# A change to a kernel

A Trainium2 kernel in raw Bass. Each change is traced through the code before it is run; then its result is given, and at the end why.

## The inputs

From the reference program:

~~~python
D_MODEL = 2048
BATCH = 1
SEQ = 256
DEPTH = 1
HEAD_DIM = 128
A_Q_HEADS = 8
A_KV_HEADS = 2
A_GROUP = A_Q_HEADS // A_KV_HEADS
WINDOW = 128
A_BLOCK = 128
B_HEADS = 8
GRID_W = 64
WIN_H = 8
WIN_W = 16
Q_COL_BLOCK = 16
K_COL_SPAN = Q_COL_BLOCK + WIN_W
D_FF = 5632
CONV_W = 3
ROPE_THETA = 10000.0
EPS = 1e-6
NEG = -1e30
A_Q_DIM = A_Q_HEADS * HEAD_DIM
A_KV_DIM = A_KV_HEADS * HEAD_DIM
B_DIM = B_HEADS * HEAD_DIM
IN_SPLITS = [A_Q_DIM, A_KV_DIM, A_KV_DIM, B_DIM, B_DIM, B_DIM, D_MODEL, D_MODEL]
IN_COLS = sum(IN_SPLITS)
NSA_HEADS = 8
NSA_KV_GROUPS = 2
NSA_HG = NSA_HEADS // NSA_KV_GROUPS
NSA_DK = 128
NSA_WIDTH = NSA_HEADS * NSA_DK
KV_W = NSA_KV_GROUPS * NSA_DK
CMP_BLOCK = 32
CMP_STRIDE = 16
SEL_BLOCK = 64
SEL_TOPN = 16
WINDOW_2 = 512
Q_BLOCK = 128
FORCE = 1e4
NEG_2 = -1e30
RET_HEADS = 4
RET_DK = 256
RET_DV = 256
RET_WIDTH = RET_HEADS * RET_DV
RET_CHUNK = 128
ROPE_BASE = 10000.0
GN_EPS = 1e-6
MIX_WIDTH = NSA_WIDTH + RET_WIDTH
T5_BUCKETS = 32
def setup_inputs(seed=0):
    out = dict(first_inputs(seed))
    for name, value in second_inputs(seed + 1).items():
        if name != "x":
            out[name + "_2"] = value
    return out
def setup_inputs(seed=0):
    import zlib
    import numpy as np
    out = dict(_drawn_inputs(seed))
    spreads = {}
    factors = {'norm_mix': 7.425,
     'a_q_norm': 8.0,
     'a_k_norm': 8.0,
     'a_sink': 8.0,
     'b_q_norm': 8.0,
     'b_k_norm': 8.0,
     'b_rpb': 3.307,
     'conv_b': 40.488,
     'cmp_pe_k_2': 64.0,
     'cmp_b1_k_2': 200.0,
     'cmp_b1_v_2': 200.0,
     'norm_ffn': 8.0,
     'norm_mix_pre_2': 4.097,
     'cmp_w1_k_2': 4.323,
     'cmp_w2_k_2': 4.268,
     'cmp_pe_v_2': 38.485,
     't5_bias_2': 7.441,
     'norm_mix_post_2': 51.546,
     'norm_mlp_pre_2': 39.886,
     'norm_mlp_post_2': 53.074}
    for name, (base, spread) in spreads.items():
        noise = np.random.default_rng([zlib.crc32(name.encode()), seed]).standard_normal(out[name].shape)
        drawn = base * np.exp(spread * noise) if base else spread * noise
        out[name] = __import__('jax').numpy.asarray(drawn.astype(out[name].dtype))
    for name, factor in factors.items():
        out[name] = (out[name] * factor).astype(out[name].dtype)
    return out
~~~

## The kernel

This version passes the check below. Parts that the changes do not touch are left out, as marked.

~~~python
import math
import numpy as np
import concourse.bass as bass
from concourse import mybir
F32 = mybir.dt.float32
F32R = mybir.dt.float32r
ACT = mybir.ActivationFunctionType
ALU = mybir.AluOpType
AX = mybir.AxisListType
P = 128
SEQ = 256
NT = SEQ // P
D = 2048
KC = D // P
# ... lines 15 to 18 left out
HD = 128
SCALE = 1.0 / math.sqrt(HD)
COLS = 512
RAW_SLOTS = 4
SPLIT_SLOTS = 4
AHEAD = 3
# ... lines 25 to 30 stand in the diff
NCMP, CMP_BLOCK, CMP_STRIDE = 15, 32, 16
UP1_PASSES = [(0, 4), (4, 4), (8, 3)]
# ... lines 33 to 46 left out
S_IN2 = _s
# ... lines 48 to 61 left out
R_IN2 = R_DOWN1[-1] + 4
# ... lines 63 to 67 left out
T_MIX1, T_MERGE, T_FFN1, T_MIX2, T_RETO, T_MLP2 = 0, 8, 16, 24, 32, 36
Q_GAIN = {"mix1": 0, "ffn1": 16, "mix2": 32, "mlp2": 48}
Q_BQ, Q_BK = 64, 65
Q_CONVW = 66
Q_CONVB = Q_CONVW + 3 * 88
Q_B1K = Q_CONVB + 88
Q_B1V = Q_B1K + 1
Q_PEK = Q_B1V + 1
Q_PEV = Q_PEK + CMP_BLOCK
Q_COLS = Q_PEV + CMP_BLOCK
FREE = 2
# ... lines 79 to 81 left out
        self.eng, self.sem, self.n, self.past = eng, sem, 0, 0
# ... lines 83 to 87 left out
    def link(self, ins):
        self.n += 1
        ins.then_inc(self.sem, 1)
        self.eng.wait_ge(self.sem, self.past + self.n)
# ... lines 92 to 121 left out
    c["cmp_mask"] = tiles(np.where(ok, 0.0, NEG).astype(f))
    c["cmp_seen"] = tiles(ok.astype(f))
# ... lines 124 to 132 left out
def pack_columns(a):
# ... lines 134 to 136 left out
    parts = [cols(a["norm_mix"]), cols(a["norm_ffn"]), cols(a["norm_mix_pre_2"]), cols(a["norm_mlp_pre_2"]),
             cols(a["b_q_norm"]), cols(a["b_k_norm"]), conv, cols(a["conv_b"]),
# ... lines 139 to 145 stand in the diff
    def at(name, shape, kb, dt=F32):
        return nc.alloc_sbuf_tensor_at(name, shape, dt, offset=int(base + kb * KB))
    x_rows = at("x_rows", [P, NT, D], 0)
    ot = at("ot", [P, KC, SEQ], 0)
# ... lines 150 to 152 left out
    ha = at("ha", [P, KC, 2, SEQ], 80, F32R)
# ... lines 154 to 164 left out
    bias = [at(f"bias{i}", [P, NT, SEQ], 190 + 2 * i) for i in range(2)]
    qk_t = [at(f"qk_t{i}", [P, 2, SEQ], 194 + 2 * i) for i in range(2)]
# ... lines 167 to 171 left out
    rows = at("rows", [P, NT, D], 148)
# ... lines 173 to 179 left out
    proj2 = at("proj2", [P, IN2_BLOCKS, NT, COLS], 148)
    ret = at("ret", [P, RET_BLOCKS, NT, COLS], 112)
    w1 = at("w1", [P, 2, CMP_BLOCK, HD], 112)
    w_gate = at("w_gate", [P, KC, N_GATES], 144)
    w_gate_h = at("w_gate_h", [P, KC, N_GATES], 145.5, F32R)
    w_gate_l = at("w_gate_l", [P, KC, N_GATES], 186, F32R)
    mix_t = at("mix_t", [P, 8, SEQ], 168)
    w2 = at("w2", [P, 2, HD], 176)
    cmp_bias = at("cmp_bias", [P, 8, NT, NCMP], 177)
    cmp_mask = at("cmp_mask", [P, NT, NCMP], 178)
    cmp_seen = at("cmp_seen", [P, NT, NCMP], 178.25)
    t5_tab = at("t5_tab", [T5_BUCKETS, 8], 178.5)
    gate24 = at("gate24", [P, NT, N_GATES], 178.75)
# ... lines 193 to 203 stand in the diff
    cmp_s = at("cmp_s", [P, 8, NT, NCMP], 144)
    cmp_p = at("cmp_p", [P, 8, NT, NCMP], 145)
    cmp_m = at("cmp_m", [P, 8, NT], 146)
    cmp_n = at("cmp_n", [P, 8, NT], 146.25)
    cmp_pt = at("cmp_pt", [NCMP, 8, SEQ], 180)
# ... lines 209 to 217 left out
    ident = at("ident", [P, P], small)
    par = at("par", [P, Q_COLS], small + 0.5)
# ... lines 220 to 237 left out
    psum = nc.alloc_psum_tensor("psum", [P, 8, COLS], F32)
    names = """
# ... lines 240 to 242 left out
      norm_ss norm_rs norm_rows tr_full tr_hi tr_lo
      an_ss an_rs a_ready bn_ss bn_rs bn_ok
      bias_ok at_qk at_qksb at_sc at_s at_nm at_p at_pn at_pt at_ptsb at_o at_osb
# ... lines 246 to 253 stand in the diff
    """.split()
    sem = {n: nc.alloc_semaphore(n) for n in names}
# ... lines 256 to 261 stand in the diff
    for h in range(8):
        heads.append(("band", h, proj, (h // 4, h % 4 * HD), (2, h // 4 * HD), (2, 256 + h // 4 * HD)))
    for h in range(8):
        heads.append(("near", h, proj, (3 + h // 4, h % 4 * HD), (5 + h // 4, h % 4 * HD),
# ... lines 266 to 269 left out
    N1, NH = 16, len(heads)
    def outs_before(n):
        return n if n <= N1 else N1 + (n - N1) // 2
    QK_BANK, SC_BANK, PT_BANK, O_BANK = 4, 5, 6, 7
# ... lines 274 to 276 left out
    def _(sp):
        def view(name):
            return a[name].rearrange("o (k p) n -> p (o k) n", p=P)
        def weight_load(u, i, src):
            if u >= RAW_SLOTS:
                sp.wait_ge(lo_done, 2 * (u - RAW_SLOTS) + 2 + 8 * i)
            sp.dma_start(raw[u % RAW_SLOTS][:], src).then_inc(raw_in[u % RAW_SLOTS], 16)
        def column_blocks(step, name, k0, groups, col, n):
            w = view(name)
            if groups == 4:
                with sp.Fori(0, n) as i:
                    for j in range(4):
                        weight_load(step // 2 + j, i, w[:, k0 + 4 * j:k0 + 4 * j + 4,
                                                        bass.ds(i * COLS + col, COLS)])
            else:
                for b in range(n):
                    for j in range(groups):
                        weight_load(step // 2 + groups * b + j, 0,
                                    w[:, k0 + 4 * j:k0 + 4 * j + 4, col + b * COLS:col + (b + 1) * COLS])
        sp.dma_start(x_rows[:], a["x"].rearrange("o (t p) n -> p (o t) n", p=P)).then_inc(sem["x_in"], 16)
        sp.dma_start(ident[:], a["ident"]).then_inc(sem["ident_in"], 16)
# ... lines 298 to 337 left out
        for (j0, n), su, sd in zip(UP1_PASSES, S_UP1, S_DOWN1):
            with sp.Fori(0, n) as i:
                for j in range(8):
                    col = (j // 4) * DFF1 + j0 * COLS
                    u = su // 2 + j
                    sp.wait_ge(lo_done, 2 * (u - RAW_SLOTS) + 2 + 16 * i)
                    sp.dma_start(raw[u % RAW_SLOTS][:], wu[:, 4 * (j % 4):4 * (j % 4) + 4,
# ... lines 345 to 351 stand in the diff
        sp.dma_start(t5_tab[:], a["t5_bias_2"]).then_inc(sem["t5_in"], 16)
        sp.dma_start(t5_up[:], a["t5_up"]).then_inc(sem["t5_in"], 16)
# ... lines 354 to 378 stand in the diff
        t5_bias(0)
        t5_bias(1)
# ... lines 381 to 409 left out
        chain = Chain(pool, sem["pool_chain"])
# ... lines 411 to 446 left out
    def _(act):
        chain = Chain(act, sem["act_chain"])
        def ahead(step, i=0, m=0):
            q = step + AHEAD
            act.wait_ge(raw_in[q // 2 % RAW_SLOTS], 16 * (q // 8 + 1) + 16 * m * i)
            if q >= SPLIT_SLOTS:
                act.wait_ge(mm_done, q - SPLIT_SLOTS + 1 + 8 * m * i)
            act.activation(wh[q % SPLIT_SLOTS][:], raw[q // 2 % RAW_SLOTS][:, 2 * (q % 2):2 * (q % 2) + 2, :],
                           ACT.Copy).then_inc(hi_done, 1)
        def row_blocks(step0, g0, n, per, evac, last=False, extra=None):
            if per != 8 or last or extra:
                for b in range(n):
                    for j in range(per):
                        if step0 + per * b + j + AHEAD < N_STEPS:
                            ahead(step0 + per * b + j)
                        if extra and b == 0:
                            extra(j)
                    evac(b, g0 + b, step0 + per * (b + 1), 0, 0)
                return
            if n % 2:
                for j in range(8):
                    ahead(step0 + j)
                evac(0, g0, step0 + 8, 0, 0)
            with act.Fori(0, n // 2) as i:
                for b in (n % 2, n % 2 + 1):
                    for j in range(8):
                        ahead(step0 + 8 * b + j, i, 2)
                    evac(b, g0 + b, step0 + 8 * (b + 1), i, 2)
        def copy_rows(dst):
            def evac(b, g, end, i, m):
                act.wait_ge(mm_done, end + 8 * m * i)
                act.activation(dst[:, b + m * i, :, :], psum[:, 2 * (g % 2):2 * (g % 2) + 2, :],
                               ACT.Copy).then_inc(row_free, 1)
            return evac
        def no_evac(b, g, end, i, m):
            pass
        def norm_sums(n, src, ready, value, done=None):
# ... lines 484 to 488 left out
        def transposed_hi(dst, fill0, chunk0, gain):
            for f in range(8):
                F = fill0 + f
                act.wait_ge(sem["tr_full"], F + 1)
                for c in range(2):
                    ins = act.activation(dst[:, 2 * f + c, 0, :], psum[:, 4 + F % 4, 256 * c:256 * c + 256],
# ... lines 495 to 501 stand in the diff
                    act.wait_ge(sem["at_sc"], n - 1)
                if heads[n][0] == "near":
                    for i, g in enumerate((Q_BQ, Q_BK)):
                        ins = act.activation(qk_t[n % 2][:, i, :], psum[:, QK_BANK, 256 * i:256 * i + 256],
# ... lines 506 to 509 left out
                ins.then_inc(sem["at_qksb"], 1)
            n = k - 1
            if j == 1 and n >= first[0]:
# ... lines 513 to 515 left out
                act.activation(prob_t[n % 2][:], psum[:, PT_BANK, :].rearrange("p (a b) -> p a b", a=2),
                               ACT.Copy).then_inc(sem["at_ptsb"], 1)
# ... lines 518 to 577 left out
        def up1_stage(p, j, v, pair, i):
# ... lines 579 to 593 left out
            if j == 4 and v == 1:
                act.wait_ge(sem["act_ready"], pair + 1)
                act.activation(hb[:, bass.ds(4 * i, 4), 0, :], act_f[:], ACT.Copy).then_inc(sem["hb_hi"], 1)
        for p, (j0, n) in enumerate(UP1_PASSES):
# ... lines 598 to 611 left out
                    if n < 4 or stage == j:
                        up1_stage(p, stage, 1, j0 + n - 1, n - 1)
# ... lines 614 to 653 stand in the diff
        for j in range(4):
            head_stage(j, NH, NH)
        act.wait_ge(mm_done, S_OUT2)
# ... lines 657 to 660 left out
        act.wait_ge(row_free, FREE + R_RET + RET_BLOCKS)
# ... lines 662 to 710 left out
    def _(dve):
        chain = Chain(dve, sem["dve_chain"])
        def ahead(step, i=0, m=0):
            q = step + AHEAD
            dve.wait_ge(hi_done, q + 1 + 8 * m * i)
            dve.tensor_tensor(wl[q % SPLIT_SLOTS][:], raw[q // 2 % RAW_SLOTS][:, 2 * (q % 2):2 * (q % 2) + 2, :],
                              wh[q % SPLIT_SLOTS][:].bitcast(F32), ALU.subtract).then_inc(lo_done, 1)
        def row_blocks(step0, g0, n, per, evac, last=False, extra=None):
# ... lines 719 to 752 left out
                ins.then_inc(sem["tr_lo"], 1)
# ... lines 754 to 756 left out
                              dst[:, :, 0, :].bitcast(F32), ALU.subtract).then_inc(sem["tr_lo"], 1)
# ... lines 758 to 824 left out
        for i, (b, t, kind, nh) in enumerate(pieces):
# ... lines 826 to 879 left out
        def add_rows(dst, add=True):
# ... lines 881 to 892 left out
        def up1_stage(p, j, v, pair, i):
# ... lines 894 to 913 left out
            if j == 5 and v == 1:
                dve.wait_ge(sem["hb_hi"], pair + 1)
# ... lines 916 to 918 left out
        for p, (j0, n) in enumerate(UP1_PASSES):
# ... lines 920 to 933 left out
                    if n < 4 or stage == j:
                        up1_stage(p, stage, 1, j0 + n - 1, n - 1)
# ... lines 936 to 985 stand in the diff
        for c in range(2):
            dve.wait_ge(sem["ot_hi"], 4 + c + 1)
            dve.tensor_tensor(ha[:, 4 * c:4 * c + 4, 1, :], mix_t[:, 4 * c:4 * c + 4, :],
                              ha[:, 4 * c:4 * c + 4, 0, :].bitcast(F32), ALU.subtract).then_inc(sem["ot_lo"], 1)
        dve.wait_ge(sem["rtab_in"], 48)
        dve.wait_ge(row_free, FREE + R_RET + RET_BLOCKS)
        for blk in range(4):
            for t in range(NT):
# ... lines 994 to 1002 left out
                dve.tensor_tensor(x2, rt[2][:], rt[3][:], ALU.add).then_inc(sem["rope_ok"], 1)
# ... lines 1004 to 1063 left out
    def _(pe):
        def rows_step(q, i, m, src, chunks, g, first, last):
            pe.wait_ge(lo_done, q + 1 + 8 * m * i)
            s = q % SPLIT_SLOTS
            for c in range(2):
                for t in range(NT):
                    acc = psum[:, 2 * (g % 2) + t, :]
                    hi = src[:, chunks[c], 0, t * P:(t + 1) * P]
                    lo = src[:, chunks[c], 1, t * P:(t + 1) * P]
                    pe.matmul(acc, hi, wh[s][:, c, :], start=first and c == 0, stop=False)
                    pe.matmul(acc, hi, wl[s][:, c, :], start=False, stop=False)
                    ins = pe.matmul(acc, lo, wh[s][:, c, :], start=False, stop=last and c == 1)
            ins.then_inc(mm_done, 1)
        def row_blocks(step0, g0, n, per, src, ready=None):
            def one(b, g, q0, i, m):
                pe.wait_ge(row_free, g + 1 + m * i)
                for j in range(per):
                    if ready:
                        ready(j)
                    rows_step(q0 + j, i, m, src, (2 * j, 2 * j + 1), g, j == 0, j == per - 1)
            if per != 8:
                for b in range(n):
                    one(b, g0 + b, step0 + per * b, 0, 0)
                return
            if n % 2:
                one(0, g0, step0, 0, 0)
            with pe.Fori(0, n // 2) as i:
                for b in (n % 2, n % 2 + 1):
                    one(b, g0 + b, step0 + 8 * b, i, 2)
        def channel_step(q, i, m, v, j):
            pe.wait_ge(lo_done, q + 1 + 8 * m * i)
            s = q % SPLIT_SLOTS
            for c in range(2):
                k = 2 * j + c
                both = ha[:, k, :, :].rearrange("p a b -> p (a b)")
                for d in range(4):
                    acc = psum[:, 4 * v + d, :]
                    hi, lo = (w[s][:, c, P * d:P * d + P] for w in (wh, wl))
# ... lines 1102 to 1107 left out
            ins.then_inc(mm_done, 1)
        def transposes(F, src, done=None):
            if F >= 4:
                pe.wait_ge(sem["tr_lo"], F - 3)
# ... lines 1112 to 1115 left out
        def norm_transposes(n, fill0):
            rows_value = {0: 2, 1: 4, 2: 6, 4: 8}[n]
            pe.wait_ge(sem["norm_rows"], rows_value)
            for f in range(8):
                transposes(fill0 + f, lambda c, t: rows[:, t, (2 * f + c) * P:(2 * f + c + 1) * P])
# ... lines 1121 to 1127 stand in the diff
                    pe.wait_ge(sem["a_ready"], 6)
                if kind == "near":
                    pe.wait_ge(sem["bn_ok"], h + 1)
                if n:
                    pe.wait_ge(sem["at_qksb"], n)
# ... lines 1133 to 1137 left out
            if j == 1 and k - 1 >= first[0]:
# ... lines 1139 to 1142 left out
                for kt in range(NT):
                    for t in range(NT):
                        ins = pe.transpose(psum[:, PT_BANK, SEQ * kt + P * t:SEQ * kt + P * t + P],
                                           prob[n % 2][:, t, P * kt:P * kt + P], ident[:])
# ... lines 1147 to 1158 stand in the diff
                kind, h, x, _, _, (vb, vc) = heads[n]
                pe.wait_ge(sem["at_ptsb"], n + 1)
                if outs_before(n):
                    pe.wait_ge(sem["at_osb"], outs_before(n))
                acc = psum[:, O_BANK, 0:SEQ]
# ... lines 1164 to 1173 left out
        for s in range(8 * GATE_BLOCKS):
            b, j = s // 8, s % 8
            g = R_GATE + b
            if j == 0:
                pe.wait_ge(row_free, g + 1)
# ... lines 1179 to 1202 left out
        def channel_blocks(step0, c0, n, ready, rows_before):
            pe.wait_ge(row_free, FREE + rows_before)
            with pe.Fori(0, n) as i:
                for v in range(2):
                    pe.wait_ge(chan_free, FREE + c0 + v - 1 + 2 * i)
# ... lines 1208 to 1214 left out
        for p, (j0, n) in enumerate(UP1_PASSES):
            pe.wait_ge(sem["tr_lo"], T_FFN1 + 8)
            channel_blocks(S_UP1[p], C_UP1[p], n, split_by(T_FFN1), rows_before)
            pe.wait_ge(chan_free, FREE + C_UP1[p] + 2 * n - 1)
# ... lines 1219 to 1300 stand in the diff
            g = R_RET + b
# ... lines 1302 to 1307 stand in the diff
        pe.wait_ge(sem["at_osb"], outs_before(NH))
        def ret_transposes(r):
            for i, (mm, ok) in enumerate((("rq_mm", "rq_ok"), ("rk_mm", "rk_ok"))):
# ... lines 1311 to 1313 left out
                for c in range(2):
                    for t in range(NT):
                        col = RET_D * (r % 2) + P * c
# ... lines 1317 to 1348 left out
                pe.wait_ge(sem["tr_lo"], T_RETO + j - 4 + 1)
# ... lines 1350 to 1352 left out
        pe.wait_ge(sem["tr_lo"], T_MLP2 + 8)
        for p in range(UP2_PASSES):
            channel_blocks(S_UP2[p], C_UP2[p], 2, split_by(T_MLP2), rows_before)
            pe.wait_ge(chan_free, FREE + C_UP2[p] + 3)
# ... lines 1357 to 1363 left out
def kernel(**inputs):
# ... lines 1365 to 1370 left out
    arrays["params"] = pack_columns(inputs)
    aps = {n: nc.dram_tensor(f"in_{n}", v.shape, mybir.dt.from_np(v.dtype), kind="ExternalInput").ap()
# ... lines 1373 to 1378 stand in the diff
~~~

## The check

Each version is built for the chip and then run in the instruction-level simulator with its race detector on. The run must end, and the outputs must be finite and agree with the reference within bounds. A version can fail by a data race, a semaphore race, a deadlock, NaN or inf, wrong values, a read of memory that it has not written, or a refusal by the build. The simulator fills memory that was never written with NaN and refuses most reads of bytes that still belong to an earlier tile.

## Change 1, to the kernel above

~~~diff
--- before.py
+++ after.py
@@ -25,6 +25,7 @@
 IN1_BLOCKS = 9
 GATE_BLOCKS = 8
 IN2_BLOCKS = 5
+IN2_ORDER = [2, 0, 1, 3, 4]
 RET_BLOCKS = 8
 N_GATES = 24
 RET_HEADS, RET_D = 4, 256
@@ -139,7 +140,7 @@
              cols(a["cmp_b1_k_2"]), cols(a["cmp_b1_v_2"]),
              np.asarray(a["cmp_pe_k_2"])[0].T, np.asarray(a["cmp_pe_v_2"])[0].T]
     return np.ascontiguousarray(np.concatenate(parts, axis=1))
-def build(nc, a, out, scratch, stop=99):
+def build(nc, a, out, scratch, scratch_cols):
     def dram(name):
         return a[name]
     base = (nc.sbuf_base + 1023) // 1024 * 1024
@@ -193,11 +194,14 @@
     kv_cmp_t = at("kv_cmp_t", [P, 4, SEQ], 180)
     cmp_in = at("cmp_in", [P, 2, CMP_BLOCK, 2, NCMP], 198)
     cmp_hid = at("cmp_hid", [P, 2, 2, NCMP], 184)
-    cmp_g1 = at("cmp_g1", [P, 2, 2, NCMP], 184.5)
-    cmp_g2 = at("cmp_g2", [P, 2, 2, NCMP], 185)
+    hid_t = at("hid_t", [2 * NCMP, 2, HD], 147)
+    gate_t = at("gate_t", [N_GATES, SEQ], 189)
+    t5_cols = at("t5_cols", [P, 4, 8], 179.75)
+    cmp_dist = at("cmp_dist", [P, 23, 8], 179)
     cmp_k = at("cmp_k", [P, 2, NCMP], 185.5)
     cmp_v = at("cmp_v", [NCMP, 2, HD], 188)
-    q_all = at("q_all", [P, 8, SEQ], 206)
+    q_all = [at(f"q_all{i}", [P, 4, SEQ], kb) for i, kb in enumerate((156, 210))]
+    k_all = at("k_all", [P, 4, SEQ], 194)
     t5_up = at("t5_up", [T5_BUCKETS, 512], 190)
     t5_ahead = at("t5_ahead", [8, 512], 194)
     t5_rows = at("t5_rows", [8, 512], 196)
@@ -246,8 +250,9 @@
       sig_done merge_rows ot_hi ot_lo x_ready
       half_ok tap_done conv_mid conv_done silu_done act_ready hb_hi hb_lo usum_done
       row_done
-      wg_in wg_hi wg_lo gate_mm gate_ok t5_in t5_mm t5_rows_ok t5_st cb_mm cb_ok
-      kvt_mm kvt_ok qall_mm qall_ok cin_ok w1_in w2_in hid_mm hid_ok kv_mm kv_ok
+      wg_in wg_hi wg_lo gate_mm gate_half gate_sum gate_tr gate_ok
+      t5_in t5_mm t5_rows_ok t5_cols_ok t5_st cmp_dist_in cb_ok hid_copied hid_tr kall_mm kall_ok
+      kvt_mm kvt_ok qall_mm qall_ok cin_ok w2_in hid_mm hid_ok kv_mm kv_ok
       cs_mm cs_ok cs_exp cs_p cpt_mm cpt_ok
       rtab_in rope_ok silu_g rq_mm rq_ok rk_mm rk_ok rs_mm rp_ok ro_mm ro_stat ro_rs ro_ok
       post_ss post_rs post_ok grow_in out_in y_rows_ok cmask_in sync_bank
@@ -256,6 +261,7 @@
     raw_in = [nc.alloc_semaphore(f"raw_in{i}") for i in range(RAW_SLOTS)]
     bias_in = [nc.alloc_semaphore(f"bias_in{i}") for i in range(2)]
     t5_bias_in = [nc.alloc_semaphore(f"t5_bias_in{i}") for i in range(2)]
+    w1_in = [nc.alloc_semaphore(f"w1_in{i}") for i in range(2)]
     (hi_done, lo_done, mm_done, row_free, chan_free) = (
         sem[n] for n in ("hi_done", "lo_done", "mm_done", "row_free", "chan_free"))
     heads = []
@@ -345,7 +351,12 @@
                                                            bass.ds(i * COLS + col, COLS)]
                                  ).then_inc(raw_in[u % RAW_SLOTS], 16)
             column_blocks(sd, "w_down", 4 * j0, n, 0, 4)
-        column_blocks(S_IN2, "w_in_2", 0, 4, 0, 1)
+        w_in2 = view("w_in_2")
+        def in2_load(u):
+            c0 = IN2_ORDER[u // 4] * COLS
+            weight_load(S_IN2 // 2 + u, 0, w_in2[:, 4 * (u % 4):4 * (u % 4) + 4, c0:c0 + COLS])
+        for u in range(4):
+            in2_load(u)
         sp.wait_ge(mm_done, S_IN2)
         sp.dma_start(w_gate[:], a["w_in_2"].rearrange("o (k p) n -> p (o k) n", p=P)
                      [:, :, IN2_BLOCKS * COLS:IN2_BLOCKS * COLS + N_GATES]).then_inc(sem["wg_in"], 16)
@@ -354,25 +365,35 @@
         sp.dma_start(t5_ahead[:], a["t5_ahead"]).then_inc(sem["t5_in"], 16)
         sp.dma_start(cmp_mask[:], a["cmp_mask"]).then_inc(sem["t5_in"], 16)
         sp.dma_start(cmp_seen[:], a["cmp_seen"]).then_inc(sem["t5_in"], 16)
-        sp.dma_start(w2[:, 0, :], a["cmp_w2_k_2"][0]).then_inc(sem["w2_in"], 16)
-        sp.dma_start(w2[:, 1, :], a["cmp_w2_v_2"][0]).then_inc(sem["w2_in"], 16)
-        for s, n in enumerate(("cmp_w1_k_2", "cmp_w1_v_2")):
-            sp.dma_start(w1[:, s, :, :], a[n].rearrange("o (l p) n -> p (o l) n", p=P)).then_inc(sem["w1_in"], 16)
-        column_blocks(S_IN2 + 8, "w_in_2", 0, 4, COLS, IN2_BLOCKS - 1)
-        w_in2 = view("w_in_2")
+        w1_views = [a[n].rearrange("o (l p) n -> p (o l) n", p=P) for n in ("cmp_w1_k_2", "cmp_w1_v_2")]
+        for u in range(4, 4 * IN2_BLOCKS):
+            in2_load(u)
+            if u < 8:
+                kv, l = (u - 4) // 2, CMP_BLOCK // 2 * (u % 2)
+                sp.dma_start(w1[:, kv, l:l + CMP_BLOCK // 2, :], w1_views[kv][:, l:l + CMP_BLOCK // 2, :]
+                             ).then_inc(w1_in[kv], 16)
+            if u == 8:
+                sp.dma_start(w2[:, 0, :], a["cmp_w2_k_2"][0]).then_inc(sem["w2_in"], 16)
+                sp.dma_start(w2[:, 1, :], a["cmp_w2_v_2"][0]).then_inc(sem["w2_in"], 16)
+            if u == 11:
+                sp.wait_ge(sem["t5_rows_ok"], 1)
+                sp.dma_start(scratch, t5_rows[:]).then_inc(sem["t5_st"], 16)
+                sp.wait_ge(sem["t5_cols_ok"], 1)
+                sp.dma_start(scratch_cols.rearrange("(c p) h -> p c h", p=P), t5_cols[:]).then_inc(sem["t5_st"], 16)
+            if u == 12:
+                sp.wait_ge(sem["t5_st"], 32)
+                sp.dma_start(cmp_dist[:], bass.AP(scratch_cols.tensor, 8, [[8, P], [128, 23], [1, 8]])
+                             ).then_inc(sem["cmp_dist_in"], 16)
         def retention_load(u):
             c0 = IN2_BLOCKS * COLS + N_GATES + u // 4 * COLS
             weight_load(S_RET // 2 + u, 0, w_in2[:, 4 * (u % 4):4 * (u % 4) + 4, c0:c0 + COLS])
         for u in range(4):
             retention_load(u)
-        sp.wait_ge(sem["t5_rows_ok"], 1)
-        sp.dma_start(scratch, t5_rows[:]).then_inc(sem["t5_st"], 16)
-        sp.wait_ge(sem["t5_st"], 16)
         def t5_bias(h):
             if h >= 2:
                 sp.wait_ge(sem["at_s"], N1 + 2 * (h - 2) + 2)
             else:
-                sp.wait_ge(sem["cb_ok"], 1)
+                sp.wait_ge(sem["t5_mm"], 2)
             for t in range(NT):
                 src = bass.AP(scratch.tensor, 512 * h + P * t + 1, [[1, P], [1, SEQ]])
                 sp.dma_start(bias[h % 2][:, 1 - t, :], src).then_inc(t5_bias_in[h % 2], 16)
@@ -495,7 +516,7 @@
                                          ACT.Copy, scale=par[:, Q_GAIN[gain] + 2 * f + c:Q_GAIN[gain] + 2 * f + c + 1])
                 ins.then_inc(sem["tr_hi"], 1)
         def head_stage(j, k, last):
-            if j == 0 and k < last:
+            if j == 0 and k < last and k < N1:
                 n = k
                 act.wait_ge(sem["at_qk"], n + 1)
                 if n >= 2:
@@ -614,40 +635,73 @@
             row_blocks(S_DOWN1[p], R_DOWN1[p], 4, 2 * n, no_evac, extra=tail)
         norm_sums(2, x_rows, row_free, FREE + R_DOWN1[-1] + 4)
         transposed_hi(ha, T_MIX2, 0, "mix2")
-        row_blocks(S_IN2, R_IN2, IN2_BLOCKS, 8, copy_rows(proj2))
-        act.wait_ge(sem["wg_in"], 16)
-        act.activation(w_gate_h[:], w_gate[:], ACT.Copy).then_inc(sem["wg_hi"], 1)
-        act.wait_ge(sem["gate_mm"], 1)
-        act.activation(gate24[:], psum[:, 6, 0:2 * N_GATES].rearrange("p (a b) -> p a b", a=2), ACT.Sigmoid
-                       ).then_inc(sem["gate_ok"], 1)
-        for f in range(2):
-            act.wait_ge(sem["kvt_mm"], f + 1)
-            act.activation(kv_cmp_t[:, 2 * f:2 * f + 2, :], psum[:, 4 + f, :].rearrange("p (a b) -> p a b", a=2),
-                           ACT.Copy).then_inc(sem["kvt_ok"], 1)
-        for f in range(4):
-            act.wait_ge(sem["qall_mm"], f + 1)
-            act.activation(q_all[:, 2 * f:2 * f + 2, :], psum[:, 4 + (f + 2) % 4, :].rearrange("p (a b) -> p a b", a=2),
-                           ACT.Copy).then_inc(sem["qall_ok"], 1)
-        for s in range(2):
-            act.wait_ge(sem["hid_mm"], s + 1)
-            act.activation(cmp_hid[:, s, :, :], psum[:, 4 + s, 0:2 * NCMP].rearrange("p (a b) -> p a b", a=2),
-                           ACT.Gelu_apprx_tanh, bias=par[:, Q_B1K + s:Q_B1K + s + 1]).then_inc(sem["hid_ok"], 1)
-        act.wait_ge(sem["kv_mm"], 1)
-        act.activation(cmp_k[:], psum[:, 6, 0:2 * NCMP].rearrange("p (a b) -> p a b", a=2), ACT.Copy
-                       ).then_inc(sem["kv_ok"], 1)
-        act.wait_ge(sem["kv_mm"], 2)
-        act.activation(cmp_v[:], psum[0:NCMP, 7, 0:2 * HD].rearrange("p (a b) -> p a b", a=2), ACT.Copy
-                       ).then_inc(sem["kv_ok"], 1)
-        act.wait_ge(sem["cs_ok"], 1)
-        act.activation(cmp_p[:], cmp_s[:], ACT.Exp).then_inc(sem["cs_exp"], 1)
-        for f in range(4):
-            act.wait_ge(sem["cpt_mm"], f + 1)
-            act.activation(cmp_pt[:, 2 * f:2 * f + 2, :], psum[0:NCMP, 4 + f, :].rearrange("p (a b) -> p a b", a=2),
-                           ACT.Copy).then_inc(sem["cpt_ok"], 1)
-        act.wait_ge(sem["t5_st"], 16)
+        def pair(bank, n=2 * SEQ, rows=P):
+            return psum[0:rows, bank, 0:n].rearrange("p (a b) -> p a b", a=2)
+        for s in range(8 * IN2_BLOCKS):
+            ahead(S_IN2 + s)
+            if s == 5:
+                act.wait_ge(sem["wg_in"], 16)
+                act.activation(w_gate_h[:], w_gate[:], ACT.Copy).then_inc(sem["wg_hi"], 1)
+            if s == 10:
+                act.wait_ge(sem["t5_mm"], 2)
+                act.activation(t5_cols[:].rearrange("p c h -> p (c h)"), psum[:, 6, 0:32], ACT.Copy
+                               ).then_inc(sem["t5_cols_ok"], 1)
+            if s == 12:
+                for f in range(2):
+                    act.wait_ge(sem["kvt_mm"], f + 1)
+                    act.activation(kv_cmp_t[:, 2 * f:2 * f + 2, :], pair(4 + f), ACT.Copy).then_inc(sem["kvt_ok"], 1)
+            if s == 14:
+                act.wait_ge(sem["gate_mm"], 1)
+                act.activation(gate_t[:], psum[0:N_GATES, 7, 0:SEQ], ACT.Copy).then_inc(sem["gate_half"], 1)
+            if s in (17, 19):
+                kv = (s - 17) // 2
+                act.wait_ge(sem["hid_mm"], kv + 1)
+                act.activation(hid_t[:, kv, :], psum[0:2 * NCMP, 4 + kv, 0:HD], ACT.Copy
+                               ).then_inc(sem["hid_copied"], 1)
+            if s == 18:
+                act.wait_ge(sem["gate_tr"], 1)
+                act.activation(gate24[:], pair(6, 2 * N_GATES), ACT.Sigmoid).then_inc(sem["gate_ok"], 1)
+            if s == 21:
+                act.wait_ge(sem["hid_tr"], 1)
+                for kv in range(2):
+                    act.activation(cmp_hid[:, kv, :, :].rearrange("p g n -> p (g n)"),
+                                   psum[:, 7, 2 * NCMP * kv:2 * NCMP * (kv + 1)],
+                                   ACT.Gelu_apprx_tanh, bias=par[:, Q_B1K + kv:Q_B1K + kv + 1]
+                                   ).then_inc(sem["hid_ok"], 1)
+            if s in (23, 28):
+                for f in range(2):
+                    i = (s == 28)
+                    act.wait_ge(sem["qall_mm"], 2 * i + f + 1)
+                    act.activation(q_all[i][:, 2 * f:2 * f + 2, :], pair(4 + f), ACT.Copy).then_inc(sem["qall_ok"], 1)
+            if s == 24:
+                act.wait_ge(sem["kv_mm"], 1)
+                act.activation(cmp_k[:], pair(6, 2 * NCMP), ACT.Copy).then_inc(sem["kv_ok"], 1)
+                act.wait_ge(sem["kv_mm"], 2)
+                act.activation(cmp_v[:].rearrange("p g d -> p (g d)"), psum[0:NCMP, 6, SEQ:2 * SEQ], ACT.Copy
+                               ).then_inc(sem["kv_ok"], 1)
+            if s == 32:
+                act.wait_ge(sem["cs_ok"], 1)
+                act.activation(cmp_p[:], cmp_s[:], ACT.Exp).then_inc(sem["cs_exp"], 1)
+            if s == 36:
+                act.wait_ge(sem["kall_mm"], 1)
+                act.wait_ge(sem["t5_st"], 32)
+                act.activation(k_all[:, 0:2, :], pair(4), ACT.Copy).then_inc(sem["kall_ok"], 1)
+            if s == 38:
+                for f in range(4):
+                    act.wait_ge(sem["cpt_mm"], f + 1)
+                    act.activation(cmp_pt[:, 2 * f:2 * f + 2, :], pair(4 + (f + 1) % 4, rows=NCMP), ACT.Copy
+                                   ).then_inc(sem["cpt_ok"], 1)
+            if s % 8 == 7:
+                g = R_IN2 + s // 8
+                act.wait_ge(mm_done, S_IN2 + s + 1)
+                act.activation(proj2[:, IN2_ORDER[s // 8], :, :], psum[:, 2 * (g % 2):2 * (g % 2) + 2, :], ACT.Copy
+                               ).then_inc(row_free, 1)
         first[0] = N1
         for s in range(8 * RET_BLOCKS):
             ahead(S_RET + s)
+            if s == 2:
+                act.wait_ge(sem["kall_mm"], 2)
+                act.activation(k_all[:, 2:4, :], pair(4), ACT.Copy).then_inc(sem["kall_ok"], 1)
             head_stage(s % 4, N1 + s // 4, NH)
             if s % 8 == 7:
                 copy_rows(ret)(s // 8, R_RET + s // 8, S_RET + s + 1, 0, 0)
@@ -936,50 +990,62 @@
             row_blocks(S_DOWN1[p], R_DOWN1[p], 4, 2 * n, add_rows(x_rows), extra=tail)
         scaled_rows(2, x_rows)
         transposed_lo(ha, T_MIX2, "mix2")
-        row_blocks(S_IN2, R_IN2, IN2_BLOCKS, 8, no_evac)
-        dve.wait_ge(sem["wg_hi"], 1)
-        dve.tensor_tensor(w_gate_l[:], w_gate[:], w_gate_h[:].bitcast(F32), ALU.subtract).then_inc(sem["wg_lo"], 1)
-        dve.wait_ge(sem["t5_in"], 80)
-        dve.wait_ge(sem["t5_mm"], 1)
-        dve.tensor_tensor(t5_rows[:], psum[0:8, 7, :], t5_ahead[:], ALU.add).then_inc(sem["t5_rows_ok"], 1)
-        dve.wait_ge(sem["cb_mm"], 1)
-        for t in range(NT):
-            ins = dve.tensor_tensor(cmp_bias[:, :, t, :],
-                                    psum[:, 6, 120 * t:120 * t + 120].rearrange("p (n h) -> p h n", h=8),
-                                    cmp_mask[:, t, :].unsqueeze(1).to_broadcast([P, 8, NCMP]), ALU.add)
-        ins.then_inc(sem["cb_ok"], 1)
-        dve.wait_ge(sem["kvt_ok"], 2)
-        for s in range(2):
-            for g in range(2):
-                src = kv_cmp_t[:, 2 * s + g, :]
-                win = bass.AP(src.tensor, src.offset, [list(src.ap[0]), [1, CMP_BLOCK], [CMP_STRIDE, NCMP]])
-                pe_col = (Q_PEK, Q_PEV)[s]
-                pe_in = par[:, pe_col:pe_col + CMP_BLOCK].unsqueeze(2).to_broadcast([P, CMP_BLOCK, NCMP])
-                ins = dve.tensor_tensor(cmp_in[:, s, :, g, :], win, pe_in, ALU.add)
-            ins.then_inc(sem["cin_ok"], 1)
-        dve.wait_ge(sem["cs_mm"], 1)
-        dve.wait_ge(sem["cb_ok"], 1)
-        flat = cmp_s[:].rearrange("p h t n -> p (h t n)")
-        chain.link(dve.scalar_tensor_tensor(flat, psum[:, 4, 0:240], SCALE,
-                                            cmp_bias[:].rearrange("p h t n -> p (h t n)"), ALU.mult, ALU.add))
-        r16 = cmp_s[:].rearrange("p h t n -> p (h t) n")
+        p16 = cmp_p[:].rearrange("p h t n -> p (h t) n")
+        s16 = cmp_s[:].rearrange("p h t n -> p (h t) n")
         m16 = cmp_m[:].rearrange("p h t -> p (h t)")
         n16 = cmp_n[:].rearrange("p h t -> p (h t)")
-        chain.link(dve.reduce_max(m16, r16, AX.X))
-        dve.tensor_tensor(r16, r16, m16.unsqueeze(2).to_broadcast([P, 16, NCMP]), ALU.subtract
-                          ).then_inc(sem["cs_ok"], 1)
-        dve.wait_ge(sem["cs_exp"], 1)
-        dve.wait_ge(sem["gate_ok"], 1)
-        p16 = cmp_p[:].rearrange("p h t n -> p (h t) n")
-        chain.link(dve.reduce_sum(n16, p16, AX.X))
-        chain.link(dve.reciprocal(n16, n16))
-        chain.link(dve.tensor_tensor(cmp_n[:], cmp_n[:], gate24[:].rearrange("p t (h b) -> p h t b", b=3)[:, :, :, 0],
-                                     ALU.mult))
-        for t in range(NT):
-            ins = dve.tensor_tensor(cmp_p[:, :, t, :], cmp_p[:, :, t, :],
-                                    cmp_seen[:, t, :].unsqueeze(1).to_broadcast([P, 8, NCMP]), ALU.mult)
-        chain.link(ins)
-        dve.tensor_tensor(p16, p16, n16.unsqueeze(2).to_broadcast([P, 16, NCMP]), ALU.mult).then_inc(sem["cs_p"], 1)
+        for s in range(8 * IN2_BLOCKS):
+            ahead(S_IN2 + s)
+            if s == 6:
+                dve.wait_ge(sem["wg_hi"], 1)
+                dve.tensor_tensor(w_gate_l[:], w_gate[:], w_gate_h[:].bitcast(F32), ALU.subtract
+                                  ).then_inc(sem["wg_lo"], 1)
+            if s == 10:
+                dve.wait_ge(sem["t5_in"], 80)
+                dve.wait_ge(sem["t5_mm"], 1)
+                dve.tensor_tensor(t5_rows[:], psum[0:8, 7, :], t5_ahead[:], ALU.add).then_inc(sem["t5_rows_ok"], 1)
+            if s in (13, 14):
+                kv = s - 13
+                dve.wait_ge(sem["kvt_ok"], kv + 1)
+                for g in range(2):
+                    src = kv_cmp_t[:, 2 * kv + g, :]
+                    win = bass.AP(src.tensor, src.offset, [list(src.ap[0]), [1, CMP_BLOCK], [CMP_STRIDE, NCMP]])
+                    pe_col = (Q_PEK, Q_PEV)[kv]
+                    pe_in = par[:, pe_col:pe_col + CMP_BLOCK].unsqueeze(2).to_broadcast([P, CMP_BLOCK, NCMP])
+                    ins = dve.tensor_tensor(cmp_in[:, kv, :, g, :], win, pe_in, ALU.add)
+                ins.then_inc(sem["cin_ok"], 1)
+            if s == 15:
+                dve.wait_ge(sem["gate_half"], 1)
+                dve.tensor_tensor(gate_t[:], psum[0:N_GATES, 7, SEQ:2 * SEQ], gate_t[:], ALU.add
+                                  ).then_inc(sem["gate_sum"], 1)
+            if s == 25:
+                dve.wait_ge(sem["cmp_dist_in"], 16)
+                for t in range(NT):
+                    src = cmp_dist[:, 8 * t + NCMP - 1, :]
+                    by_block = bass.AP(src.tensor, src.offset, [list(src.ap[0]), [1, 8], [-8, NCMP]])
+                    ins = dve.tensor_tensor(cmp_bias[:, :, t, :], by_block,
+                                            cmp_mask[:, t, :].unsqueeze(1).to_broadcast([P, 8, NCMP]), ALU.add)
+                chain.link(ins)
+            if s == 31:
+                dve.wait_ge(sem["cs_mm"], 1)
+                chain.link(dve.scalar_tensor_tensor(cmp_s[:].rearrange("p h t n -> p (h t n)"), psum[:, 7, 0:240], SCALE,
+                                                    cmp_bias[:].rearrange("p h t n -> p (h t n)"), ALU.mult, ALU.add))
+                chain.link(dve.reduce_max(m16, s16, AX.X))
+                dve.tensor_tensor(s16, s16, m16.unsqueeze(2).to_broadcast([P, 16, NCMP]), ALU.subtract
+                                  ).then_inc(sem["cs_ok"], 1)
+            if s == 33:
+                dve.wait_ge(sem["cs_exp"], 1)
+                dve.wait_ge(sem["gate_ok"], 1)
+                chain.link(dve.reduce_sum(n16, p16, AX.X))
+                chain.link(dve.reciprocal(n16, n16))
+                chain.link(dve.tensor_tensor(cmp_n[:], cmp_n[:],
+                                             gate24[:].rearrange("p t (h b) -> p h t b", b=3)[:, :, :, 0], ALU.mult))
+                for t in range(NT):
+                    ins = dve.tensor_tensor(cmp_p[:, :, t, :], cmp_p[:, :, t, :],
+                                            cmp_seen[:, t, :].unsqueeze(1).to_broadcast([P, 8, NCMP]), ALU.mult)
+                chain.link(ins)
+                dve.tensor_tensor(p16, p16, n16.unsqueeze(2).to_broadcast([P, 16, NCMP]), ALU.mult
+                                  ).then_inc(sem["cs_p"], 1)
         for s in range(8 * RET_BLOCKS):
             ahead(S_RET + s)
             head_stage(s % 4, N1 + s // 4, NH)
@@ -1121,7 +1187,7 @@
         def split_by(fill0):
             return lambda j: pe.wait_ge(sem["tr_lo"], fill0 + j + 1)
         def head_stage(j, k, last):
-            if j == 0 and k < last:
+            if j == 0 and k < last and k < N1:
                 n = k
                 kind, h, x, (qb, qc), (kb, kc_), _ = heads[n]
                 if kind == "band":
@@ -1147,12 +1213,18 @@
                 ins.then_inc(sem["at_pt"], 1)
             if j == 2 and k < last:
                 n = k
-                pe.wait_ge(sem["at_qksb"], n + 1)
+                kind, h = heads[n][:2]
+                if n < N1:
+                    pe.wait_ge(sem["at_qksb"], n + 1)
+                    q_t, k_t = qk_t[n % 2][:, 0, :], qk_t[n % 2][:, 1, :]
+                else:
+                    pe.wait_ge(sem["kall_ok"], 1 if kind == "slc" else 2)
+                    q_t, k_t = q_all[h // 4][:, h % 4, :], k_all[:, 2 * (kind == "win") + h // 4, :]
                 if n:
                     pe.wait_ge(sem["at_s"], n)
                 for t in range(NT):
-                    ins = pe.matmul(psum[:, SC_BANK, SEQ * t:SEQ * t + SEQ], qk_t[n % 2][:, 0, P * t:P * t + P],
-                                    qk_t[n % 2][:, 1, :], start=True, stop=True)
+                    ins = pe.matmul(psum[:, SC_BANK, SEQ * t:SEQ * t + SEQ], q_t[:, P * t:P * t + P], k_t,
+                                    start=True, stop=True)
                 ins.then_inc(sem["at_sc"], 1)
             if j == 3 and k - 1 >= first[0]:
                 n = k - 1
@@ -1219,82 +1291,104 @@
             row_blocks(S_DOWN1[p], R_DOWN1[p], 4, 2 * n, hb, hb_by(j0, 4))
             rows_before = R_DOWN1[p] + 4
         norm_transposes(2, T_MIX2)
-        row_blocks(S_IN2, R_IN2, IN2_BLOCKS, 8, ha, split_by(T_MIX2))
-        pe.wait_ge(sem["tr_lo"], T_MIX2 + 8)
-        pe.wait_ge(sem["wg_lo"], 1)
-        for t in range(NT):
-            acc = psum[:, 6, N_GATES * t:N_GATES * t + N_GATES]
-            for k in range(KC):
-                hi, lo = (ha[:, k, x, t * P:(t + 1) * P] for x in range(2))
-                pe.matmul(acc, hi, w_gate_h[:, k, :], start=k == 0, stop=False)
-                pe.matmul(acc, hi, w_gate_l[:, k, :], start=False, stop=False)
-                ins = pe.matmul(acc, lo, w_gate_h[:, k, :], start=False, stop=k == KC - 1)
-        ins.then_inc(sem["gate_mm"], 1)
-        pe.wait_ge(sem["t5_in"], 80)
-        pe.matmul(psum[0:8, 7, :], t5_tab[:], t5_up[:], start=True, stop=True).then_inc(sem["t5_mm"], 1)
-        pe.wait_ge(row_free, FREE + R_IN2 + IN2_BLOCKS)
-        for f in range(2):
+        def four_transposes(bank, src, rows=P):
             for c in range(2):
                 for t in range(NT):
-                    col = (2 * f + c) * HD
-                    ins = pe.transpose(psum[:, 4 + f, SEQ * c + P * t:SEQ * c + P * t + P],
-                                       proj2[:, 2, t, col:col + HD], ident[:])
-            ins.then_inc(sem["kvt_mm"], 1)
-        for f in range(4):
-            if f == 0:
+                    ins = pe.transpose(psum[0:rows, bank, SEQ * c + P * t:SEQ * c + P * t + P], src(c, t), ident[:])
+            return ins
+        def in2_step(s):
+            b, j = s // 8, s % 8
+            g = R_IN2 + b
+            if j == 0:
+                pe.wait_ge(row_free, g + 1)
+            if b == 0:
+                pe.wait_ge(sem["tr_lo"], T_MIX2 + j + 1)
+            rows_step(S_IN2 + s, 0, 0, ha, (2 * j, 2 * j + 1), g, j == 0, j == 7)
+        for s in range(8 * IN2_BLOCKS):
+            in2_step(s)
+            if s == 8:
+                pe.wait_ge(sem["t5_in"], 80)
+                pe.matmul(psum[0:8, 7, :], t5_tab[:], t5_up[:], start=True, stop=True).then_inc(sem["t5_mm"], 1)
+                for c in range(4):
+                    ins = pe.matmul(psum[:, 6, 8 * c:8 * c + 8], t5_up[:, P * c:P * c + P], t5_tab[:],
+                                    start=True, stop=True)
+                ins.then_inc(sem["t5_mm"], 1)
+            if s == 10:
+                pe.wait_ge(row_free, FREE + R_IN2 + 1)
+                for f in range(2):
+                    four_transposes(4 + f, lambda c, t: proj2[:, 2, t, (2 * f + c) * HD:(2 * f + c + 1) * HD]
+                                    ).then_inc(sem["kvt_mm"], 1)
+            if s == 12:
+                pe.wait_ge(sem["wg_lo"], 1)
+                pe.wait_ge(sem["t5_rows_ok"], 1)
+                acc = psum[0:N_GATES, 7, :]
+                for k in range(KC):
+                    both = ha[:, k, :, :].rearrange("p a b -> p (a b)")
+                    if k == 0:
+                        pe.matmul(acc, w_gate_h[:, k, :], both, start=True, stop=False)
+                    pe.matmul(acc[:, 0:SEQ], w_gate_l[:, k, :], ha[:, k, 0, :], start=False, stop=False)
+                    if k:
+                        ins = pe.matmul(acc, w_gate_h[:, k, :], both, start=False, stop=k == KC - 1)
+                ins.then_inc(sem["gate_mm"], 1)
+            if s in (15, 17):
+                kv = (s - 15) // 2
+                pe.wait_ge(w1_in[kv], 32)
+                pe.wait_ge(sem["cin_ok"], kv + 1)
+                pe.wait_ge(sem["kvt_ok"], kv + 1)
+                for l in range(CMP_BLOCK):
+                    ins = pe.matmul(psum[0:2 * NCMP, 4 + kv, 0:HD], cmp_in[:, kv, l, :, :].rearrange("p g n -> p (g n)"),
+                                    w1[:, kv, l, :], start=l == 0, stop=l == CMP_BLOCK - 1)
+                ins.then_inc(sem["hid_mm"], 1)
+            if s == 16:
+                pe.wait_ge(sem["gate_sum"], 1)
+                pe.wait_ge(sem["t5_cols_ok"], 1)
+                for t in range(NT):
+                    ins = pe.transpose(psum[:, 6, N_GATES * t:N_GATES * (t + 1)], gate_t[:, P * t:P * t + P],
+                                       ident[0:N_GATES, 0:N_GATES])
+                ins.then_inc(sem["gate_tr"], 1)
+            if s == 20:
+                pe.wait_ge(sem["hid_copied"], 2)
+                for kv in range(2):
+                    ins = pe.transpose(psum[:, 7, 2 * NCMP * kv:2 * NCMP * (kv + 1)], hid_t[:, kv, :],
+                                       ident[0:2 * NCMP, 0:2 * NCMP])
+                ins.then_inc(sem["hid_tr"], 1)
+            if s in (21, 26):
+                i = (s == 26)
+                pe.wait_ge(row_free, FREE + R_IN2 + 2 + i)
+                if i:
+                    pe.wait_ge(sem["qall_ok"], 2)
+                for f in range(2):
+                    four_transposes(4 + f, lambda c, t: proj2[:, i, t, (2 * f + c) * HD:(2 * f + c + 1) * HD]
+                                    ).then_inc(sem["qall_mm"], 1)
+            if s == 22:
+                pe.wait_ge(sem["w2_in"], 32)
+                pe.wait_ge(sem["hid_ok"], 2)
                 pe.wait_ge(sem["gate_ok"], 1)
-            elif f == 1:
-                pe.wait_ge(sem["t5_rows_ok"], 1)
-            else:
-                pe.wait_ge(sem["kvt_ok"], f - 1)
-            for c in range(2):
-                for t in range(NT):
-                    h = 2 * f + c
-                    ins = pe.transpose(psum[:, 4 + (f + 2) % 4, SEQ * c + P * t:SEQ * c + P * t + P],
-                                       proj2[:, h // 4, t, h % 4 * HD:h % 4 * HD + HD], ident[:])
-            ins.then_inc(sem["qall_mm"], 1)
-        pe.wait_ge(sem["qall_ok"], 1)
-        for t in range(NT):
-            for n in range(NCMP):
-                off = 256 + P * t - CMP_STRIDE * n - (CMP_BLOCK - 1)
-                ins = pe.matmul(psum[:, 6, 120 * t + 8 * n:120 * t + 8 * n + 8], t5_up[:, off:off + P], t5_tab[:],
-                                start=True, stop=True)
-        ins.then_inc(sem["cb_mm"], 1)
-        pe.wait_ge(sem["w1_in"], 32)
-        pe.wait_ge(sem["w2_in"], 32)
-        for s in range(2):
-            pe.wait_ge(sem["qall_ok"], 3 + s)
-            pe.wait_ge(sem["cin_ok"], s + 1)
-            for l in range(CMP_BLOCK):
-                ins = pe.matmul(psum[:, 4 + s, 0:2 * NCMP], w1[:, s, l, :],
-                                cmp_in[:, s, l, :, :].rearrange("p g n -> p (g n)"),
-                                start=l == 0, stop=l == CMP_BLOCK - 1)
-            ins.then_inc(sem["hid_mm"], 1)
-        pe.wait_ge(sem["hid_ok"], 1)
-        pe.wait_ge(sem["cb_ok"], 1)
-        pe.matmul(psum[:, 6, 0:2 * NCMP], w2[:, 0, :], cmp_hid[:, 0, :, :].rearrange("p g n -> p (g n)"),
-                  start=True, stop=True).then_inc(sem["kv_mm"], 1)
-        pe.wait_ge(sem["hid_ok"], 2)
-        for g in range(2):
-            ins = pe.matmul(psum[0:NCMP, 7, HD * g:HD * g + HD], cmp_hid[:, 1, g, :], w2[:, 1, :],
-                            start=True, stop=True)
-        ins.then_inc(sem["kv_mm"], 1)
-        pe.wait_ge(sem["kv_ok"], 1)
-        for h in range(8):
-            for t in range(NT):
-                c = (h * NT + t) * NCMP
-                ins = pe.matmul(psum[:, 4, c:c + NCMP], q_all[:, h, P * t:P * t + P], cmp_k[:, h // 4, :],
-                                start=True, stop=True)
-        ins.then_inc(sem["cs_mm"], 1)
-        pe.wait_ge(sem["cs_p"], 1)
-        pe.wait_ge(sem["kv_ok"], 2)
-        for f in range(4):
-            for c in range(2):
-                for t in range(NT):
-                    ins = pe.transpose(psum[0:NCMP, 4 + f, SEQ * c + P * t:SEQ * c + P * t + P],
-                                       cmp_p[:, 2 * f + c, t, :], ident[:])
-            ins.then_inc(sem["cpt_mm"], 1)
-        pe.wait_ge(sem["cpt_ok"], 4)
+                pe.matmul(psum[:, 6, 0:2 * NCMP], w2[:, 0, :], cmp_hid[:, 0, :, :].rearrange("p g n -> p (g n)"),
+                          start=True, stop=True).then_inc(sem["kv_mm"], 1)
+                for g in range(2):
+                    ins = pe.matmul(psum[0:NCMP, 6, SEQ + HD * g:SEQ + HD * g + HD], cmp_hid[:, 1, g, :], w2[:, 1, :],
+                                    start=True, stop=True)
+                ins.then_inc(sem["kv_mm"], 1)
+            if s == 29:
+                pe.wait_ge(sem["kv_ok"], 1)
+                pe.wait_ge(sem["qall_ok"], 4)
+                for h in range(8):
+                    for t in range(NT):
+                        c = (h * NT + t) * NCMP
+                        ins = pe.matmul(psum[:, 7, c:c + NCMP], q_all[h // 4][:, h % 4, P * t:P * t + P],
+                                        cmp_k[:, h // 4, :], start=True, stop=True)
+                ins.then_inc(sem["cs_mm"], 1)
+            if s == 34:
+                pe.wait_ge(row_free, FREE + R_IN2 + 4)
+                four_transposes(4, lambda c, t: proj2[:, 3, t, c * HD:(c + 1) * HD]).then_inc(sem["kall_mm"], 1)
+            if s == 36:
+                pe.wait_ge(sem["cs_p"], 1)
+                pe.wait_ge(sem["kv_ok"], 2)
+                for f in range(4):
+                    if f == 3:
+                        pe.wait_ge(sem["kall_ok"], 1)
+                    four_transposes(4 + (f + 1) % 4, lambda c, t: cmp_p[:, 2 * f + c, t, :], NCMP).then_inc(sem["cpt_mm"], 1)
         first[0] = N1
         for s in range(8 * RET_BLOCKS):
             b, j = s // 8, s % 8
@@ -1302,6 +1396,10 @@
             if j == 0:
                 pe.wait_ge(row_free, g + 1)
             rows_step(S_RET + s, 0, 0, ha, (2 * j, 2 * j + 1), g, j == 0, j == 7)
+            if s == 1:
+                pe.wait_ge(row_free, FREE + R_IN2 + IN2_BLOCKS)
+                pe.wait_ge(sem["cpt_ok"], 4)
+                four_transposes(4, lambda c, t: proj2[:, 4, t, c * HD:(c + 1) * HD]).then_inc(sem["kall_mm"], 1)
             head_stage(s % 4, N1 + s // 4, NH)
         for j in range(4):
             head_stage(j, NH, NH)
@@ -1373,6 +1471,7 @@
            for n, v in arrays.items()}
     out = nc.dram_tensor("out", (1, SEQ, D), F32, kind="ExternalOutput").ap()
     scratch = nc.dram_tensor("distance_rows", (8, 512), F32, kind="Internal").ap()
-    build(nc, aps, out, scratch)
+    scratch_cols = nc.dram_tensor("distance_columns", (512, 8), F32, kind="Internal").ap()
+    build(nc, aps, out, scratch, scratch_cols)
     r = run_bass_kernel_spmd(nc, [{f"in_{n}": v for n, v in arrays.items()}], core_ids=[0])
     return r.results[0]["out"]
~~~

### Trace

1. The hunks in order.
 - `IN2_ORDER`, the new `build` argument and `scratch_cols` in DRAM.
 - SBUF: `hid_t` 147, `gate_t` 189, `t5_cols` 179.75, `cmp_dist` 179, `q_all` split to 156 and 210, `k_all` 194.
 - Semaphore names; `w1_in` becomes two.
 - SP: block order 2,0,1,3,4, `w1` in halves, scratch stores at u=11, `cmp_dist` load at u=12, `t5_bias` gated by `t5_mm`.
 - ACT, DVE and PE: side work placed inside the 40 in2 steps; `head_stage` j=0 only below N1; slc/win scores read `q_all` and `k_all`. Banks 4 to 7.

2. SBUF bytes. `w_gate_h` is 16*24*4 = 1536 B, 145.5 to 147. `hid_t` takes 147 to 148, where `proj2` begins. `cmp_dist` is 23*8*4 = 736 B, ending below 179.75; `t5_cols` is 128 B, ending below 180. `gate_t` fills 189 to 190, between `cmp_v` and `t5_up`. `q_all[1]`, 210 to 214, lies in the old `q_all` range. No printed buffer collides except where reuse is intended.

3. Does `q_all[0]` at 156 destroy live data? `proj2` blocks are 4 KiB, so it covers block 2, the cmp k/v block. The only printed readers of block 2 are the s=10 transposes. ACT writes at s=23 after `qall_mm`, which PE raises at s=21. Block 2 is dead by then.

4. `k_all` covers `t5_ahead` (194) and `t5_rows` (196). ACT writes at s=36 after `t5_st` 32, so the store from `t5_rows` has landed. DVE read `t5_ahead` before `t5_rows_ok`, on which that store waits. Both halves are ordered. Their new, longer life through the retention steps depends on buffers in lines 167 to 171 and 209 to 217, which are left out.

5. Distance table. Column c of PE's output holds table rows 128c+p. The DMA reads element 8+8p+128c+h, so `cmp_dist[p,c,h]` is row 1+p+16c; the maximum 1+127+352 = 480 is inside 512. DVE starts at block 8t+14 and steps -8: row 1+p+128t+224-16n = 225+p+128t-16n. The old offset was 256+128t-16n-31, the same. For t=1, n=0 the block is 22, the last of 23. The values agree.

6. DRAM ordering. SP issues two stores on `t5_st` and waits for 32 before `cmp_dist` and before any `t5_bias` read. Only the full 32 is waited on, so a mixed count cannot release a reader. Each `w1_in[kv]` likewise gets two DMAs and a wait for 32. `t5_bias(0)` overwrites `t5_up` at 190; `t5_mm` 2 means both its matmul groups are done.

7. Gates. `acc` is 24 rows by 512 in bank 7. k=0 starts with h times hi|lo, then adds l times hi; later k do both, the last with stop. Columns 0:256 hold h·hi+l·hi, and 256:512 hold h·lo. ACT copies the first half, and DVE adds the second with one PSUM input. PE transposes [24,128] with a 24-square identity into bank 6, after `t5_cols_ok`. This equals the old sum.

8. Compressed hidden layer. Output [30,128] in bank 4+kv, copied to `hid_t`, transposed to [128,30] in bank 7. The bias is then per channel again, and `cmp_hid` order g,n holds. PE s=15 waits `kvt_ok` 1 and s=17 waits `kvt_ok` 2, so banks 4 and 5 are empty. The s=20 write to bank 7 follows `gate_sum`, waited at s=16.

9. Bank 6 now holds both the k and v results. Can ACT read `cmp_k` after `kv_mm` 1 while PE still writes the v columns? The Trainium skill's PSUM page makes that a collision even on disjoint columns. ACT at s=24 first executes `ahead(S_IN2 + 24)`, with q local 27, hence `mm_done` ≥ S_IN2+24. That is raised by PE step 23, behind the s=22 matmuls; the TensorE page says matmuls complete in program order. Both v matmuls are finished before ACT reads, so this closes.

10. Other banks. Bank 7 at s=29 follows `hid_ok` 2. At s=34 bank 4 follows `qall_ok` 4. At s=36 the banks are 5, 6, 7, 4: covered by `qall_ok` 4, `kv_ok` 2, `cs_p` (after DVE's `cs_mm` read), and `kall_ok` 1 at f=3. Retention s=1 waits `cpt_ok` 4 before bank 4, and SC_BANK 5 is first written at s=2. No two engines meet.

11. Deadlock, first trips. ACT s=10 needs PE s=8. DVE s=10 needs the same. PE s=10 needs ACT's evacuation at s=7, giving `row_free` FREE+R_IN2+1. DVE s=13 needs ACT s=12, which needs PE s=10. PE s=12 needs DVE s=6 and s=10. PE s=16 needs DVE s=15, which needs ACT s=14 and PE s=12. All point backwards.

12. Middle and last. PE s=26 needs ACT s=23 (block 1 evacuated and `qall_ok` 2); ACT s=28 needs PE s=26. DVE s=31 needs PE s=29, ACT s=32 needs DVE s=31, DVE s=33 needs ACT s=32, PE s=36 needs DVE s=33 and ACT s=36; ACT s=38 needs PE s=36. SP u=11 needs local split 15, made at DVE s=12, past both t5 actions at s=10. DVE s=25 needs SP u=12, released by split 17 at DVE s=14. No cycle.

13. Block indices: s//8 = 0 stores to `proj2[2]`, 1 to [0], 2 to [1], then 3 and 4. The s=21 and s=26 transposes read blocks 0 and 1 after `row_free` +2 and +3; s=34 reads block 3 after +4, and retention s=1 reads block 4 after +5. The index `i` is a bool there, usable as an integer.

14. Removed j=0 for n ≥ 16 takes `at_qk` and `at_qksb` increments with it. The printed users sit under the same guard or under `n < N1`. PE j=2 waits `kall_ok` 1 or 2 instead, met by ACT s=36 and retention s=2. Head 17 reaches j=2 at retention s=6, later than both. DVE's own head stages are left out; the kind names tested are in lines 266 to 269, also left out.

15. Weighing. No printed fault remains. The riskiest new access is ACT's `cmp_k` read of bank 6 beside PE's v matmuls, closed by the `mm_done` wait inside `ahead(S_IN2 + 24)`. The residual risk is the prolonged life of `q_all` and `k_all` against unprinted buffers. The forecast is a pass.

Verdict before the run: it passes the check (chance of passing: 80 in 100).

### Result

The version passed the check.

## Why change 1 passed

A near version failed with a semaphore race:

~~~text
SemaphoreRace: PE (I-13264) waits for semaphore $183 w1_in >= 32, which can be met by SP (I-753) (incremented it to 32) and also by SP (I-759) (incremented it to 64): on hardware the wait may pass after either.
~~~

From that version to this one:

~~~diff
--- before.py
+++ after.py
@@ -253,5 +253,5 @@
       wg_in wg_hi wg_lo gate_mm gate_half gate_sum gate_tr gate_ok
       t5_in t5_mm t5_rows_ok t5_cols_ok t5_st cmp_dist_in cb_ok hid_copied hid_tr kall_mm kall_ok
-      kvt_mm kvt_ok qall_mm qall_ok cin_ok w1_in w2_in hid_mm hid_ok kv_mm kv_ok
+      kvt_mm kvt_ok qall_mm qall_ok cin_ok w2_in hid_mm hid_ok kv_mm kv_ok
       cs_mm cs_ok cs_exp cs_p cpt_mm cpt_ok
       rtab_in rope_ok silu_g rq_mm rq_ok rk_mm rk_ok rs_mm rp_ok ro_mm ro_stat ro_rs ro_ok
@@ -262,4 +262,5 @@
     bias_in = [nc.alloc_semaphore(f"bias_in{i}") for i in range(2)]
     t5_bias_in = [nc.alloc_semaphore(f"t5_bias_in{i}") for i in range(2)]
+    w1_in = [nc.alloc_semaphore(f"w1_in{i}") for i in range(2)]
     (hi_done, lo_done, mm_done, row_free, chan_free) = (
         sem[n] for n in ("hi_done", "lo_done", "mm_done", "row_free", "chan_free"))
@@ -371,5 +372,5 @@
                 kv, l = (u - 4) // 2, CMP_BLOCK // 2 * (u % 2)
                 sp.dma_start(w1[:, kv, l:l + CMP_BLOCK // 2, :], w1_views[kv][:, l:l + CMP_BLOCK // 2, :]
-                             ).then_inc(sem["w1_in"], 16)
+                             ).then_inc(w1_in[kv], 16)
             if u == 8:
                 sp.dma_start(w2[:, 0, :], a["cmp_w2_k_2"][0]).then_inc(sem["w2_in"], 16)
@@ -1332,5 +1333,5 @@
             if s in (15, 17):
                 kv = (s - 15) // 2
-                pe.wait_ge(sem["w1_in"], 32 * (kv + 1))
+                pe.wait_ge(w1_in[kv], 32)
                 pe.wait_ge(sem["cin_ok"], kv + 1)
                 pe.wait_ge(sem["kvt_ok"], kv + 1)
~~~

The place where the near version broke is the compressed weight load. SP now fetches `w1` in four halves, at u = 4 to 7, and PE consumes one `kv` at s = 15 and the other at s = 17.

In the near version all four DMAs raised `sem["w1_in"]` by 16, to 64 in total, and PE waited for `32 * (kv + 1)`. The message says the wait for 32 can be met by either of two SP instructions, one that brought the count to 32 and one that brought it to 64. So 32 did not identify the two halves of `kv` = 0.

The deciding rule comes from the message and the Trainium skill's DMA page: DMAs finish independently, and increments of several in flight on one semaphore can fill each other's count.

In this version `.then_inc(w1_in[kv], 16)` gives each semaphore exactly two DMAs, 32 in all, and `pe.wait_ge(w1_in[kv], 32)` asks for the whole total. No other increment can meet it. The two `t5_st` stores are safe likewise: SP waits only for their full 32 before any reader.

The trace in hindsight. The forecast was right. Step 6 decided it: two DMAs per `w1_in[kv]` and a wait for the full 32, which is exactly what the near version lacked, though the trace gave it one sentence and called the bank 6 read the riskiest access. Step 9's count holds: `ahead(S_IN2 + 24)` waits for `mm_done` ≥ S_IN2 + 24, after the s = 22 matmuls. Steps 4, 14 and 15 rested partly on left-out lines: the buffers that could meet `k_all` and `q_all`, the DVE head stages and the kind names. The pass settles those doubts for the simulator only.

To carry over. When one load is cut into several DMAs that are consumed in parts, count every increment on the semaphore: a wait for less than the total of the DMAs in flight does not say which parts have landed, so each separately consumed part needs its own semaphore or a wait for the whole total, unless the later DMAs are ordered after that wait or after the increments it counts.
